# A change to a kernel

A Trainium2 kernel in Tile. Each change is traced through the code before it is run; then its result is given, and at the end why.

## The inputs

From the reference program:

~~~python
D_MODEL = 1024
BATCH = 1
SEQ = 1024
DEPTH = 1
DEC_BATCH = 8
DEC_SEQ = 16
PAST_LEN = 2048
CHUNK = 64
HEAD_DIM = 64
H_A = 8
H_B = 8
W_A = H_A * HEAD_DIM
W_B = H_B * HEAD_DIM
BAND_CHUNKS = 8
BAND_PAST = BAND_CHUNKS * CHUNK
BAND_LEN = BAND_PAST + CHUNK
MAX_REL = 128
Q_BLOCK = 128
PLE_DIM = 256
PEER_HEADS = 8
PEER_DK = 128
N_KEYS = 128
N_EXPERTS = N_KEYS * N_KEYS
PEER_TOPK = 16
PEER_TOKEN_BLOCK = 256
RMS_EPS = 1e-6
FORGET_BIAS_INIT = 3.0
IN_W = 3 * W_A + H_A + 3 * W_B + 2 * D_MODEL
IN_SPLITS = [int(s) for s in np.cumsum([W_A, W_A, W_A, H_A, W_B, W_B, W_B, D_MODEL])]
kernel_name = "fox_chunkband_peer_streaming_encoder"
~~~

The reference program's inputs, by name, type and shape:

~~~text
x_prompt: float32 [1, 1024, 1024]
x_sample: float32 [8, 16, 1024]
cache_a_k: float32 [1, 8, 2048, 8, 64]
cache_a_v: float32 [1, 8, 2048, 8, 64]
cache_a_logf: float32 [1, 8, 2048, 8]
cache_b_k: float32 [1, 8, 512, 8, 64]
cache_b_v: float32 [1, 8, 512, 8, 64]
p_prompt: float32 [1, 1, 1024, 256]
p_sample: float32 [1, 8, 16, 256]
g_mix: float32 [1, 1024]
w_in: float32 [1, 1024, 5128]
b_f: float32 [1, 8]
qn_a: float32 [1, 64]
kn_a: float32 [1, 64]
qn_b: float32 [1, 64]
kn_b: float32 [1, 64]
rel_bias_b: float32 [1, 8, 257]
w_up_a: float32 [1, 512, 1024]
w_up_b: float32 [1, 512, 1024]
w_out: float32 [1, 1024, 1024]
g_ffn: float32 [1, 1024]
peer_wq: float32 [1, 1024, 1024]
peer_subkeys: float32 [1, 8, 2, 128, 64]
peer_u: float32 [1, 16384, 1024]
peer_v: float32 [1, 16384, 1024]
g_ple: float32 [1, 1024]
w_ple_gate: float32 [1, 1024, 1024]
w_ple_proj: float32 [1, 256, 1024]
~~~

## The kernel

This version passes the check below. Parts that the changes do not touch are left out, as marked.

~~~python
from contextlib import ExitStack
from collections import deque
import concourse.bass as bass
import concourse.tile as tile
from concourse import mybir
from concourse.masks import make_identity
F32 = mybir.dt.float32
F32R = mybir.dt.float32r
BF = mybir.dt.bfloat16
I32 = mybir.dt.int32
U32 = mybir.dt.uint32
AF = mybir.ActivationFunctionType
OP = mybir.AluOpType
AX = mybir.AxisListType
PSUM = bass.MemoryType.PSUM
P = 128
D = 1024
NT = 9
# ... lines 19 to 26 left out
SM = 6
PB = (2, 2)
SETUP = -1500
SC = (16, 10, 8)
NH = (6, 5, 5)
RING = 5
GD = 2
# ... lines 34 to 42 stand in the diff
    nc = tc.nc
    top = ExitStack()
    def pool(stack, name, bufs=1, **kw):
        return stack.enter_context(tc.tile_pool(name=name, bufs=bufs, reuse_waits="tile", **kw))
    const = pool(top, "const")
    dram = pool(top, "dram", space=bass.MemoryType.DRAM)
    psb = psz = pss = psv = None
    wide = [0]
    def psum(stack, nb, nz, ns, w, nv=0):
        nonlocal psb, psz, pss, psv
# ... lines 53 to 55 left out
        psv = pool(stack, f"psv{nb}{nz}{w}", nv, space=PSUM) if nv else None
# ... lines 57 to 60 left out
    gat = steps = None
    def bank(name, w=512):
        return psb.tile([P, 512], F32, tag="b1", name=name)
    def zbank(name):
        return psz.tile([P, 512], F32, tag="z", name=name)
    def abank(name, i):
        return (zbank if i % 2 == 0 else bank)(name)
    def evac(out, in_):
        nc.scalar.copy(out, in_)
    ident = const.tile([P, P], F32, name="ident")
    make_identity(nc, ident)
    ident_b = const.tile([P, P], BF, name="ident_b")
    nc.vector.tensor_copy(ident_b, ident)
# ... lines 74 to 86 left out
    def const_loads():
        nc.sync.dma_start(qn, I["qn"])
        nc.vector.tensor_scalar(qn, qn, -0.125, None, op0=OP.mult)
        nc.sync.dma_start(kn, I["kn"].rearrange("(o a) c -> o a c", o=1).broadcast_to([P, 2, P]))
        nc.sync.dma_start(bfv, I["b_f"].rearrange("(o a) -> o a", o=1).broadcast_to([P, 8]))
        nc.sync.dma_start(rb0, I["rb0"].rearrange("(o a) -> o a", o=1).broadcast_to([P, 8]))
# ... lines 93 to 95 left out
    fr = ExitStack()
# ... lines 97 to 161 left out
    def wload(src, nk, w, name, extra=None, eng=None):
# ... lines 163 to 177 left out
    def mm3(out, lh, ll, ws, a=0, b=None, first=True, last=True):
        nk = len(ws)
        for k, (wh, wl) in enumerate(ws):
# ... lines 181 to 188 left out
    def transposed(aT, row, s0, name, scale=None):
# ... lines 190 to 203 left out
    def norm_phase(g, tiles, aT):
        rs = ExitStack()
        row = pool(rs, f"row{g}", 2, **({"side": "right"} if g == 0 else {}))
        xs = []
        for t in tiles:
            xs.append(row.tile([P, D], F32, tag="x", name=f"x{t}", bufs=len(tiles) if g == 0 else 2))
# ... lines 210 to 215 left out
        for n, t in enumerate(tiles):
# ... lines 217 to 221 left out
            nc.vector.scalar_tensor_tensor(sq, x, r, gm, op0=OP.mult, op1=OP.mult)
            transposed(aT, sq, n * P, f"n1{t}")
        rs.close()
    def attention_phase(g, tiles, aT, yT):
        st = ExitStack()
# ... lines 227 to 236 left out
        if dec is not None:
            with tc.high_priority(offset=SETUP):
# ... lines 239 to 242 left out
        def load_unit(u):
            br = u // 4
            ws = wload(I["wu"][u], 8, 384, f"wu{g}{u}", extra=I["wfl"] if u == UNITS[0] else None,
# ... lines 246 to 255 left out
            if br == 1:
                Dn = at.tile([P, 2, 256], F32, tag="Dn", name=f"Dn{g}{u}")
                nc.sync.dma_start(Dn, I["biasP"][u - 4])
                for h in range(2):
                    hh = 2 * (u - 4) + h
                    nc.vector.tensor_scalar(Dn[:, h, :], Dn[:, h, :], rb0[:, hh:hh + 1], -1.0,
                                            op0=OP.subtract, op1=OP.mult)
                    nc.vector.memset(Dn[0:64, h, 192:256], BIG)
            return ws, kT, vU, Dn
        def project(u, n, t, ws, kT, vU, Dn):
# ... lines 266 to 270 left out
            if u == UNITS[0]:
                nc.vector.tensor_tensor(fl[:, n, :], z[:, 384:392], bfv, op=OP.add)
            kq = at.tile([P, 256], F32, tag="kq", name=f"kq{nm}", bufs=3 if TS in tiles else 2)
            ss = small.tile([P, 8], F32, tag="ss", name=f"ssz{nm}")
            for h in range(4):
                nc.scalar.activation(kq[:, 64 * h:64 * h + 64], z[:, 64 * h:64 * h + 64], AF.Square, accum_out=ss[:, h:h + 1])
            r = rstd_of(ss[:, 0:4], 64, 4, f"kq{nm}")
            nc.vector.tensor_tensor(kq.rearrange("p (h c) -> p h c", h=4), z[:, 0:256].rearrange("p (h c) -> p h c", h=4),
# ... lines 279 to 285 stand in the diff
            elif t >= 4:
                rows = slice((t - 4) * P, (t - 3) * P)
                ko, vo, cu = O["kB"], O["vB"], u - 4
            else:
                ko = None
            if ko is not None:
                nc.sync.dma_start(ko[rows, cu * P:(cu + 1) * P], kq[:, 0:P])
                nc.sync.dma_start(vo[rows, cu * P:(cu + 1) * P], vt)
            tp = bank(f"tp{nm}")
            nc.tensor.transpose(tp[:, 0:P], kq[:, 0:P], ident)
            nc.tensor.transpose(tp[:, P:2 * P], kq[:, P:2 * P], ident)
            qp = at.tile([P, 2, P], F32, tag="qp", name=f"qp{nm}", bufs=2 * nts if TS in tiles else nts + 1)
            nc.gpsimd.memset(qp, 0.0)
            if t == TS:
                kTs = at.tile([P, P], F32, tag="kTs", name=f"kTs{nm}")
                nc.scalar.copy(kTs, tp[:, 0:P])
                q4 = qp.rearrange("p a c -> p (a c)").rearrange("p (b h i) -> p b h i", b=8, h=2)
                for h in range(2):
                    s = slice(64 * h, 64 * h + 64)
                    nc.scalar.activation(q4[s, :, h, :], tp[s, P:2 * P].rearrange("p (b i) -> p b i", i=16),
                                         AF.Copy, scale=qn[s, br:br + 1])
                pending.append(decode(u, br, qp, kTs, vU[:, slot[TS], :], n, at, dec, yT))
            else:
                nc.scalar.copy(kT[:, t * P:(t + 1) * P], tp[:, 0:P])
                for h in range(2):
                    s = slice(64 * h, 64 * h + 64)
                    nc.scalar.activation(qp[s, h, :], tp[s, P:2 * P], AF.Copy, scale=qn[s, br:br + 1])
                if g < len(GROUPS) - 1:
                    nc.sync.dma_start(kT_d[u, :, t * P:(t + 1) * P], kT[:, t * P:(t + 1) * P])
                    nc.sync.dma_start(v_d[u, :, t, :], vt)
                pending.append([lambda: prompt(g, u, br, t, n, qp, kT, vU, Dn, at, yT)])
# ... lines 317 to 322 left out
        last = []
        for u in UNITS:
            unit = load_unit(u)
            pending.clear()
            for n, t in enumerate(tiles):
                project(u, n, t, *unit)
                if u != UNITS[0]:
                    for f in last[n]:
                        f()
            last = order(list(pending))
            if u == UNITS[0]:
                logf(g, tiles, fl, at, dec)
        for l in last:
# ... lines 336 to 338 left out
    def logf(g, tiles, fl, at, dec):
# ... lines 340 to 345 left out
        nc.scalar.activation(u_, u_, AF.Exp, scale=-1.0)
# ... lines 347 to 386 left out
        if TS in tiles:
            i = tiles.index(TS)
            nc.sync.dma_start(lf_d, lT[0:8, i, :])
            cs = dec.tile([P, 2176], F32, tag="N", name="cs")
# ... lines 391 to 393 left out
            nc.vector.tensor_tensor_scan(cs[:, 0:2064], ones.broadcast_to([P, 2064]), cs[:, 0:2064], 0.0, op0=OP.mult, op1=OP.add)
            cS = dec.tile([P, 2064], F32R, name="cS", bufs=1)
            nc.scalar.copy(cS, cs[:, 0:2064])
            nc.vector.tensor_tensor(cS[64:128, :], cs[64:128, 0:2064], cS[64:128, :].bitcast(F32), op=OP.subtract)
            logf.cS = cS
    pmax = [0]
    def softmax_rows(N, n, nmin, at, name):
        p = at.tile([P, pmax[0]], F32, tag="p", name=f"p{name}", bufs=PB[pmax[0] > 512])
        sm = small.tile([P, 2], F32, tag="sm", name=f"sm{name}")
        nc.scalar.activation(p[:, 0:n], N, AF.Exp, bias=nmin, scale=-1.0, accum_out=sm[:, 0:1])
# ... lines 404 to 406 left out
    def prompt(g, u, br, t, n, qp, kT, vU, Dn, at, yT):
        nm = f"{g}{u}{t}"
        nk = t + 1 if br == 0 else min(t, 4) + 1
        k0 = t + 1 - nk
        W = nk * P
        po = bank(f"po{nm}")
        both = W <= 512 and wide[0] == 1024
        for h in range(2):
            if h == 0 or not both:
                N2 = sbank(f"N{nm}{h}")
            N = N2[:, 512 * h:512 * h + 512] if both else N2
            for c0 in range(0, W, 512):
                c1 = min(W, c0 + 512)
                last = c1 == W
                rhs = kT[:, k0 * P + c0:k0 * P + c1]
                if br == 0:
                    nc.tensor.matmul(N[:, c0:c1], qp[:, h, :], rhs, start=True, stop=False)
                    nc.tensor.matmul(N[:, c0:c1], sel_p[:, 2 * u + h:2 * u + h + 1].broadcast_to([P, P]), cP[:, c0:c1], start=False, stop=not last)
                    if last:
                        nc.tensor.matmul(N[:, W - P:W], ident_b, m_diag, start=False, stop=True)
                else:
                    corner = nk == 5 and c0 == 0
# ... lines 429 to 432 left out
            if br == 0:
                nc.vector.tensor_reduce(mn[:, 0:1], N[:, 0:W], axis=AX.X, op=OP.min)
                m = mn[:, 0:1]
            else:
                v = min(256, W)
                if W > v:
                    nc.vector.tensor_reduce(mn[:, 0:1], N[:, 0:W - v], axis=AX.X, op=OP.min)
                nc.vector.tensor_tensor_reduce(N[:, W - v:W], N[:, W - v:W], Dn[:, h, 256 - v:256], 1.0,
                                               mn[:, 0:1] if W > v else 3.0e38, OP.add, OP.min, mn[:, 1:2])
# ... lines 442 to 444 left out
            for j0 in range(0, nk, 4):
                j1 = min(nk, j0 + 4)
                ps = bank(f"pt{nm}{h}{j0}")
                for j in range(j0, j1):
                    nc.tensor.transpose(ps[:, (j - j0) * P:(j - j0 + 1) * P], p[:, j * P:(j + 1) * P], ident)
                evac(pT[:, j0:j1, :], ps[:, 0:(j1 - j0) * P].rearrange("p (j c) -> p j c", c=P))
# ... lines 451 to 456 stand in the diff
        L = 2048 if br == 0 else 512
        nj = L // P
        nk = nj + 1
        W = L + P
        q3 = qp.rearrange("p a c -> p (a c)").rearrange("p (b q) -> p b q", b=8)
        state = {}
        def scores(s):
            nm = f"d{u}{s}"
            N = dec.tile([P, 2176], F32, tag="N", name=f"N{nm}")
            mn = small.tile([P, 8], F32, tag="mnd", name=f"mn{nm}", bufs=2)
            kc = []
            for b4 in range(4):
                b = 4 * s + b4
                if br == 0:
                    parts = []
                    for q in range(4):
                        kt = dec.tile([P, 512], F32, tag="kc", name=f"kc{nm}{b4}{q}", bufs=KC)
                        nc.sync.dma_start(kt, I["kA"][b, uu, :, q * 512:(q + 1) * 512])
                        parts.append(kt)
                else:
                    kt = dec.tile([P, 512], F32, tag="kc", name=f"kc{nm}{b4}", bufs=KC)
                    nc.sync.dma_start(kt, I["kB"][b, uu])
                    parts = [kt]
                kc.append(parts)
            if br == 1:
                bs = dec.tile([P, 528], F32, tag="bs", name=f"bs{nm}", bufs=1)
                for b4 in range(4):
                    nc.sync.dma_start(bs[32 * b4:32 * b4 + 32, :], I["biasS"][2 * uu:2 * uu + 2].rearrange("h i c -> (h i) c"))
            nch = L // 512
            for q in range(nch + 1):
# ... lines 487 to 500 left out
                if br == 0:
                    nc.scalar.copy(N[:, q * 512:q * 512 + w], ps)
                    nc.vector.tensor_reduce(mn[:, q:q + 1], ps, axis=AX.X, op=OP.min)
                else:
# ... lines 505 to 507 left out
                    else:
                        nc.vector.tensor_tensor(o.rearrange("p (b j) -> p b j", j=16), ps.rearrange("p (b j) -> p b j", j=16),
                                                bs[:, 512:528].unsqueeze(1).broadcast_to([P, 8, 16]), op=OP.subtract)
                        nc.vector.tensor_reduce(mn[:, 0:1], N[:, 0:W], axis=AX.X, op=OP.min)
# ... lines 512 to 514 left out
            nc.scalar.activation(N[:, 0:W], N[:, 0:W], AF.Exp, bias=mn[:, 6:7] if br == 0 else mn[:, 0:1],
                                 scale=-1.0, accum_out=sm[:, 0:1])
            nc.vector.reciprocal(sm[:, 1:2], sm[:, 0:1])
            state[s] = (N, sm)
        def outputs(s):
# ... lines 520 to 522 left out
            for j0 in range(0, nk, 4):
                j1 = min(nk, j0 + 4)
                ps = bank(f"pt{nm}{j0}")
                for j in range(j0, j1):
                    nc.tensor.transpose(ps[:, (j - j0) * P:(j - j0 + 1) * P], N[:, j * P:(j + 1) * P], ident)
                evac(pT[:, j0:j1, :], ps[:, 0:(j1 - j0) * P].rearrange("p (j c) -> p j c", c=P))
            po = bank(f"po{nm}")
            for j0 in range(0, nk, 4):
                vcs = []
                for b4 in range(4):
                    if j0 == nj:
                        vcs.append(None)
                        continue
                    vc = dec.tile([P, 4, P], F32, tag="kc", name=f"vc{nm}{b4}{j0}", bufs=KC)
                    nc.sync.dma_start(vc, I["vA" if br == 0 else "vB"][4 * s + b4, uu, :, j0:j0 + 4, :])
                    vcs.append(vc)
                for j in range(j0, min(nk, j0 + 4)):
                    for b4 in range(4):
                        rhs = vcs[b4][:, j - j0, :] if j < nj else vU
                        nc.tensor.matmul(po[32 * b4:32 * b4 + 32, 0:P], pT[:, j, 32 * b4:32 * b4 + 32], rhs,
                                         start=j == 0, stop=j == nk - 1)
            ob = dec.tile([P, P], F32, tag="ob", name=f"ob{nm}")
            nc.scalar.mul(ob, po[:, 0:P], sm[:, 1:2])
            yd = bank(f"yd{nm}")
            nc.tensor.transpose(yd[:, 0:P], ob, ident)
            for h in range(2):
                src = yd[64 * h:64 * h + 64, 0:P].rearrange("p (b h i) -> p b h i", b=4, h=2)[:, :, h, :]
                dst = yT[64 * h:64 * h + 64, u, n * P + 64 * s:n * P + 64 * s + 64].rearrange("p (b i) -> p b i", i=16)
                nc.scalar.copy(dst, src)
        return [lambda: scores(0), lambda: scores(1), lambda: outputs(0), lambda: outputs(1)]
    h1_d = [dram.tile([P, D], F32, name=f"h1_d{t}") for t in range(NT)]
    n2_d = [dram.tile([P, D], F32, name=f"n2_d{t}") for t in range(NT)]
    rt_d = [dram.tile([3, P, P], F32, name=f"rt_d{t}") for t in range(NT)]
    DT = list(DENSE)
    TD = len(DT) * P
    NC = TD // 32
    G_d = dram.tile([NC, P, P, 32], F32, name="G_d")
    h2_d = [dram.tile([P, D], F32, name=f"h2_d{t}") for t in range(NT)]
    ge_d = dram.tile([len(PRE), P, TD], F32, name="ge_d")
    def merge_phase(g, tiles, ym, aT, yT):
        st = ExitStack()
        aTh, aTl = aT
        mr = pool(st, f"mr{g}", 1, side="right")
        m1 = ExitStack()
# ... lines 567 to 569 left out
        mrow = [mr.tile([P, D], F32, name=f"mr{g}{n}", bufs=1) for n in range(nts)]
        for cg in range(2):
            cs = slice(cg * 512, cg * 512 + 512)
            for br in range(2):
                ws = wload(I["wg"][cg, :, :, br * 512:br * 512 + 512], 8, 512, f"wg{g}{cg}{br}")
                up = mg.tile([P, 4, 512], F32, tag="up", name=f"up{g}{cg}{br}", bufs=2 if g < 2 else 1)
                nc.sync.dma_start(up, I["wup"][cg, :, 4 * br:4 * br + 4, :])
                for n, t in enumerate(tiles):
                    ns = slice(n * P, n * P + P)
# ... lines 579 to 588 stand in the diff
                        nc.vector.scalar_tensor_tensor(tg, tg, 1.0, pu, op0=OP.add, op1=OP.mult)
                        nc.vector.tensor_tensor(mrow[n][:, cs], mrow[n][:, cs], tg, op=OP.add)
        for n, t in enumerate(tiles):
            transposed(aT, mrow[n], n * P, f"mt{g}{t}", scale=0.5)
        m1.close()
        ym.close()
        wpools(st, f"o{g}", 512, 2, 6)
        mg = pool(st, f"mh{g}", 2)
        gf = mg.tile([P, D], F32, name=f"gf{g}", bufs=1)
        nc.sync.dma_start(gf, I["gv"][1:2, :].broadcast_to([P, D]))
        for cg in range(2):
            cs = slice(cg * 512, cg * 512 + 512)
            ws = wload(I["wout"][cg], 8, 512, f"wo{g}{cg}")
            for n, t in enumerate(tiles):
                ns = slice(n * P, n * P + P)
                xr = mg.tile([P, 512], F32, tag="xr", name=f"xr{g}{cg}{t}", bufs=3)
# ... lines 605 to 611 stand in the diff
            ss = small.tile([P, 8], F32, tag="ss", name=f"ss2{t}")
            nc.scalar.activation(n2, mrow[n], AF.Square, accum_out=ss[:, 0:1])
            r = rstd_of(ss[:, 0:1], D, 1, f"n2{t}")
            nc.vector.scalar_tensor_tensor(n2, mrow[n], r, gf, op0=OP.mult, op1=OP.mult)
            nc.sync.dma_start(n2_d[t], n2)
            transposed(aT, n2, n * P, f"n2t{g}{t}")
        st.close()
    def route_phase(g, tiles, aT, first=None):
        r2s = ExitStack()
        aTh, aTl = aT
        r2 = pool(r2s, f"r2{g}", 1, side="right")
        st = ExitStack()
        wpools(st, f"q{g}", 512, 2, 3)
        rt = pool(st, f"rt{g}", 2)
        if first is not None:
# ... lines 627 to 632 left out
        for p in range(2):
            nc.sync.dma_start(skbd[64 * p:64 * p + 64, :, P * p:P * p + P], I["sk"][p])
# ... lines 635 to 640 left out
        for h in range(8):
            sg = wst.tile([P, 8, P], F32, tag="st", name=f"wq{g}{h}s")
            nc.sync.dma_start(sg, I["wq"][h])
            hi = whl.tile([P, 8, P], F32R, tag="hi", name=f"wq{g}{h}h")
            lo = whl.tile([P, 8, P], F32R, tag="lo", name=f"wq{g}{h}l")
            nc.scalar.copy(hi, sg)
            lo_eng.tensor_tensor(lo, sg, hi.bitcast(F32), op=OP.subtract)
            qT = rt.tile([P, T], F32, tag="qT", name=f"qT{g}{h}")
            for s in range(nsp):
# ... lines 650 to 655 left out
                nc.scalar.copy(qT[:, c], ps[:, 0:Nw])
            for n, t in enumerate(tiles):
                ps = bank(f"sc{g}{h}{t}")
                nc.tensor.matmul(ps[:, 0:256], qT[:, n * P:(n + 1) * P], skbd[:, h, :], start=True, stop=True)
                sc = r2.tile([P, 256], F32, tag="sc", name=f"sc{g}{h}{t}", bufs=SC[g])
                nc.scalar.copy(sc, ps[:, 0:256])
                with tc.high_priority(offset=MID[g]):
# ... lines 663 to 667 left out
        with tc.high_priority(offset=MID[g]):
# ... lines 669 to 677 left out
    def route_tile(rt, iota16, tops, topi, nm, t):
        s4 = tops.rearrange("p (h q) k -> p h q k", q=2)
        cs = rt.tile([P, 8, 80], F32, tag="cs", name=f"cs{nm}")
        s1, s2 = s4[:, :, 0, :], s4[:, :, 1, :]
        nc.vector.tensor_tensor(cs[:, :, 0:64].rearrange("p h (a b) -> p h a b", b=8),
                                s1[:, :, 0:8].unsqueeze(3).broadcast_to([P, 8, 8, 8]),
                                s2[:, :, 0:8].unsqueeze(2).broadcast_to([P, 8, 8, 8]), op=OP.add)
        nc.vector.tensor_tensor(cs[:, :, 64:72], s1[:, :, 0:1].broadcast_to([P, 8, 8]), s2[:, :, 8:16], op=OP.add)
        nc.vector.tensor_tensor(cs[:, :, 72:80], s1[:, :, 8:16], s2[:, :, 0:1].broadcast_to([P, 8, 8]), op=OP.add)
        bv = rt.tile([P, 8, 16], F32, tag="bv", name=f"bv{nm}")
        bp = rt.tile([P, 8, 16], U32, tag="bp", name=f"bp{nm}")
        for h in range(8):
            topk16(bv[:, h, :], bp[:, h, :], cs[:, h, :])
# ... lines 691 to 694 left out
        nc.vector.tensor_reduce(sm, gt, axis=AX.X, op=OP.add)
        nc.vector.reciprocal(sm, sm)
        nc.vector.tensor_tensor(gt, gt, sm.unsqueeze(2).broadcast_to([P, 8, 16]), op=OP.mult)
# ... lines 698 to 706 left out
        nc.vector.tensor_scalar(e8, r, 8.0, 8.0, op0=OP.is_equal, op1=OP.mult)
        nc.vector.tensor_scalar(e9, r, 9.0, None, op0=OP.is_equal)
        ab = rt.tile([P, 2, P], BF, tag="ab", name=f"ab{nm}")
        nc.vector.scalar_tensor_tensor(tt, c, -1.0, e9, op0=OP.add, op1=OP.mult)
        nc.vector.tensor_tensor(r, r, tt, op=OP.add)
        nc.vector.tensor_tensor(ab[:, 0, :], r, e8, op=OP.subtract)
        nc.vector.tensor_tensor(tt, c, e9, op=OP.mult)
        nc.vector.tensor_tensor(tt, c, tt, op=OP.subtract)
        nc.vector.tensor_tensor(ab[:, 1, :], tt, e8, op=OP.add)
# ... lines 716 to 718 left out
        ij = rt.tile([P, 2, P], F32, tag="ij", name=f"ij{nm}", bufs=1)
        for q in range(2):
            for hf in range(2):
# ... lines 722 to 726 left out
                nc.vector.tensor_tensor(o4, o4, i4[:, 4 * hf:4 * hf + 4, q, :].unsqueeze(2).broadcast_to([P, 4, 16, 16]),
                                        op=OP.mult)
                for w in (8, 4, 2):
                    nc.vector.tensor_tensor(oh[:, :, 0:w], oh[:, :, 0:w], oh[:, :, w:2 * w], op=OP.add)
                nc.vector.tensor_tensor(ij[:, q, hs], oh[:, :, 0], oh[:, :, 1], op=OP.add)
        if t in DENSE:
            for k, src in enumerate((ij[:, 0, :], ij[:, 1, :], gt.rearrange("p h k -> p (h k)"))):
                nc.sync.dma_start(rt_d[t][k], src)
# ... lines 735 to 830 stand in the diff
        ga = pool(st, "pga", side="right")
        pl = pool(st, "pl", 2)
        wpools(st, "p", 512, 2, 5)
        TG = len(gtiles) * P
        aTg = (ga.tile([P, 8, TG], F32R, name="aTgh"), ga.tile([P, 8, TG], F32R, name="aTgl"))
        gp = pl.tile([P, D], F32, name="gp", bufs=1)
        nc.sync.dma_start(gp, I["gv"][2:3, :].broadcast_to([P, D]))
        wpp = pl.tile([P, 2, 2, 512], F32, name="wpp", bufs=1)
        nc.sync.dma_start(wpp, I["wpp"].rearrange("c p k n -> p c k n"))
        items = []
        for n, t in enumerate(gtiles):
            items.append((t, n, aTg, None))
        for n, t in enumerate(dtiles):
            items.append((t, n, aTd, yacc[n]))
        for t, n, aT, h2 in items:
            if h2 is None:
                h2 = hp.tile([P, D], F32, tag="s", name=f"h2{t}", bufs=3)
                nc.sync.dma_start(h2, h2_d[t])
            n3 = hp.tile([P, D], F32, tag="s", name=f"n3{t}", bufs=3)
            ss = small.tile([P, 8], F32, tag="ss", name=f"ss3{t}")
            nc.scalar.activation(n3, h2, AF.Square, accum_out=ss[:, 0:1])
            r = rstd_of(ss[:, 0:1], D, 1, f"n3{t}")
            nc.vector.scalar_tensor_tensor(n3, h2, r, gp, op0=OP.mult, op1=OP.mult)
            transposed(aT, n3, n * P, f"n3t{t}")
        for cg in range(2):
            cs = slice(cg * 512, cg * 512 + 512)
            ws = wload(I["wpg"][cg], 8, 512, f"wp{cg}")
            for t, n, aT, h2 in items:
                ns = slice(n * P, n * P + P)
                pT = pl.tile([P, 2, P], F32, tag="pT", name=f"ppT{cg}{t}")
                nc.sync.dma_start(pT, I["pT"][:, :, t * P:(t + 1) * P])
                if h2 is None:
                    hr = pl.tile([P, 512], F32, tag="hr", name=f"hr{cg}{t}")
                    nc.sync.dma_start(hr, h2_d[t][:, cs])
                else:
                    hr = h2[:, cs]
                zp = abank(f"zp{cg}{t}", items.index((t, n, aT, h2)) + cg)
                mm3(zp, aT[0][:, :, ns], aT[1][:, :, ns], ws)
                tg = pl.tile([P, 512], F32, tag="tg", name=f"tgp{cg}{t}")
                nc.scalar.activation(tg, zp, AF.Tanh, scale=0.5)
# ... lines 871 to 873 left out
                nc.vector.scalar_tensor_tensor(tg, tg, 1.0, pp, op0=OP.add, op1=OP.mult)
                nc.vector.scalar_tensor_tensor(hr, tg, 0.5, hr, op0=OP.mult, op1=OP.add)
                nc.sync.dma_start(O["y"][t * P:(t + 1) * P, cs], hr)
        st.close()
    def expand_phase():
        st = ExitStack()
        ex = pool(st, "ex", 2)
        W = 8
# ... lines 882 to 885 left out
        def prepare(t):
            src = ex.tile([P, 3, P], F32, tag="src", name=f"src{t}")
            nc.sync.dma_start(src, rt_d[t].rearrange("k p c -> p k c"))
            ps = bank(f"rT{t}")
            for k in range(3):
                nc.tensor.transpose(ps[:, k * P:(k + 1) * P], src[:, k, :], ident)
            rb = ex.tile([P, 2, P], BF, tag="rb", name=f"rb{t}")
            nc.scalar.copy(rb, ps[:, 0:2 * P].rearrange("p (k c) -> p k c", k=2))
            gT = ex.tile([P, P], F32, tag="gT", name=f"gT{t}")
            nc.scalar.copy(gT, ps[:, 2 * P:3 * P])
            return rb, gT
        ready = prepare(DT[0])
        for n, t in enumerate(DT):
            rb, gT = ready
            for c0 in range(0, P, W):
                if c0 % 32 == 0:
                    stage = ex.tile([P, P, 32], F32, tag="stage", name=f"stage{t}{c0}")
                cw = slice(c0, c0 + W)
                oa = ex.tile([P, P, W], BF, tag="oa", name=f"oa{t}_{c0}")
                ga = ex.tile([P, W, P], F32, tag="ga", name=f"ga{t}_{c0}")
                ob = ex.tile([P, W, P], F32, tag="obb", name=f"obb{t}_{c0}")
                nc.vector.tensor_tensor(oa, iota_i, rb[:, 0, cw].unsqueeze(1).broadcast_to([P, P, W]), op=OP.is_equal)
                nc.vector.tensor_tensor(ob, iota, rb[:, 1, cw].unsqueeze(2).broadcast_to([P, W, P]), op=OP.is_equal)
                if (c0 // W) % GD == 0:
                    nc.vector.tensor_tensor(ga, oa.rearrange("p i c -> p c i"),
                                            gT[:, cw].unsqueeze(2).broadcast_to([P, W, P]), op=OP.mult)
                else:
                    for c in range(W):
                        nc.scalar.mul(ga[:, c, :], oa[:, :, c], gT[:, c0 + c:c0 + c + 1])
                for b0 in range(0, W, 4):
                    pg = (bank if b0 % 8 == 0 else zbank)(f"pg{t}{c0}{b0}")
# ... lines 917 to 928 stand in the diff
    def split(out_h, out_l, src, eng):
        nc.scalar.copy(out_h, src)
        return eng.tensor_tensor(out_l, src, out_h.bitcast(F32), op=OP.subtract)
    def hidden(dn, ge, j, n2h, n2l, eng, pre=False):
        us = dn.tile([P, D], F32, tag="s", name=f"us{j}", bufs=3).rearrange("p (k i) -> p k i", k=8)
        nc.sync.dma_start(us, I["uT"][j])
        uh = dn.tile([P, 8, P], F32R, tag="uh", name=f"uh{j}")
        ul = dn.tile([P, 8, P], F32R, tag="ul", name=f"ul{j}")
        split(uh, ul, us, eng)
# ... lines 938 to 940 left out
        else:
            ps = [abank(f"hd{j}_{sp}", j % 3) for sp in range(nsp)]
# ... lines 943 to 947 left out
        for sp in range(nsp):
            nc.scalar.activation(ge[:, sp * Nw:(sp + 1) * Nw], ps[sp][:, 0:Nw], AF.Gelu_apprx_tanh)
    def hidden_phase(dn, n2h, n2l):
        with tc.high_priority(offset=FILL):
            for q, j in enumerate(PRE):
                ge = dn.tile([P, TD], F32, tag="ge", name=f"gp{j}")
                hidden(dn, ge, j, n2h, n2l, nc.gpsimd, True)
                nc.sync.dma_start(ge_d[q], ge)
    def dense_phase(hp, yacc, n2h, n2l):
        st = ExitStack()
        dn = pool(st, "dn", 2)
        GR = 4
        def weights(j):
# ... lines 961 to 964 left out
            ge = hp.tile([P, TD], F32, tag="ge", name=f"ge{j}")
            if j in PRE:
                nc.sync.dma_start(ge, ge_d[PRE.index(j)])
            else:
                hidden(hp, ge, j, n2h, n2l, nc.vector)
            ge3 = ge.rearrange("p (c t) -> p c t", t=32)
# ... lines 971 to 977 stand in the diff
            nc.sync.dma_start(vs, I["pv"][j * P:(j + 1) * P, :])
# ... lines 979 to 984 stand in the diff
                ns = slice(n * P, n * P + P)
                py = sbank(f"py{jn}{n}")
                for q, (vh, vl, wh, wl) in enumerate(grp):
                    a, z = q == 0, q == len(grp) - 1
                    for hf in range(2):
                        c = slice(512 * hf, 512 * hf + 512)
                        nc.tensor.matmul(py[:, c], wh[:, ns], vh[:, c], start=a, stop=False)
# ... lines 992 to 997 stand in the diff
            for q in range(j, j + GR):
                vs.append(values(q))
                if q + 1 < P:
                    ws.append(weights(q + 1))
            if j == 0:
                for n, t in enumerate(DT):
                    nc.sync.dma_start(yacc[n], h1_d[t])
# ... lines 1005 to 1007 left out
    def drain(g, tiles, aT):
        ym = ExitStack()
        ypp = pool(ym, f"yt{g}")
        yT = ypp.tile([P, 8, len(tiles) * P], F32, name=f"yT{g}")
        attention_phase(g, tiles, aT, yT).close()
        merge_phase(g, tiles, ym, aT, yT)
    def pair(stack, g, n, **kw):
        p = pool(stack, f"aT{g}", **kw)
# ... lines 1016 to 1023 stand in the diff
    psum(p0, 3, 2, 3, 512)
    for g, tiles in enumerate(GROUPS):
# ... lines 1026 to 1032 stand in the diff
            p0.close()
            psum(top, 2, 1, 2, 1024, 1)
        lo_eng = nc.gpsimd if g < 2 else nc.vector
        mine = ExitStack()
        new = pair(mine, g, len(tiles), side="right" if g % 2 else "left")
        if g == 0:
            norm_phase(g, tiles, new)
        else:
            r2s, res = route_phase(g - 1, GROUPS[g - 1], aT, lambda: norm_phase(g, tiles, new))
            r2s.close()
# ... lines 1043 to 1048 stand in the diff
    hp = pool(hs, "hp", 2)
# ... lines 1050 to 1061 stand in the diff
    hs.close()
    held.close()
    fr.close()
    top.close()
INS = {
    "x": (1152, 1024), "gv": (3, 1024), "wu": (8, 128, 8, 384), "wfl": (128, 8, 8), "qn": (128, 2), "kn": (2, 128),
    "b_f": (8,), "rb0": (8,), "biasP": (4, 128, 2, 256), "biasS": (8, 16, 528), "lfA": (64, 2048),
# ... lines 1069 to 1071 left out
    "pu": (16384, 1024), "pv": (16384, 1024), "uT": (128, 128, 8, 128),
}
OUTS = {"y": (1152, 1024), "kA": (1152, 512), "vA": (1152, 512), "lf": (8, 1152), "kB": (640, 512), "vB": (640, 512)}
def layout(i):
# ... lines 1076 to 1080 left out
    for br in range(2):
        o = 0 if br == 0 else 1544
        for u in range(4):
            s = slice(u * 128, u * 128 + 128)
            q, k, v = (w[:, o + 512 * j:o + 512 * j + 512][:, s] for j in range(3))
            units.append(np.concatenate([k, q, v], axis=1).reshape(8, 128, 384).transpose(1, 0, 2))
# ... lines 1087 to 1103 left out
    out = {
        "x": x, "gv": np.stack([a["g_mix"][0], a["g_ffn"][0], a["g_ple"][0]]),
        "wu": np.stack(units), "wfl": w[:, 1536:1544].reshape(8, 128, 8).transpose(1, 0, 2),
        "qn": np.stack([np.tile(a["qn_a"][0], 2), np.tile(a["qn_b"][0], 2)], axis=1),
# ... lines 1108 to 1112 left out
        "wg": np.stack([np.concatenate([cols(w[:, o + 512 * g:o + 512 * g + 512]) for o in (3080, 4104)], axis=2)
                        for g in range(2)]),
        "wup": np.stack([np.concatenate([cols(a[n][0][:, 512 * g:512 * g + 512]) for n in ("w_up_a", "w_up_b")], axis=1)
# ... lines 1116 to 1124 left out
def kernel(**inputs):
# ... lines 1126 to 1130 left out
    arrays, ins, outs = {}, {}, {}
    for k, shape in INS.items():
        arrays[f"in_{k}"] = lay[k]
        ins[k] = nc.dram_tensor(f"in_{k}", shape, F32, kind="ExternalInput").ap()
    for k, shape in OUTS.items():
        outs[k] = nc.dram_tensor(f"out_{k}", shape, F32, kind="ExternalOutput").ap()
# ... lines 1137 to 1150 left out
~~~

## The check

Each version is built for the chip and then run in the instruction-level simulator with its race detector on. The run must end, and the outputs must be finite and agree with the reference within bounds. A version can fail by a data race, a semaphore race, a deadlock, NaN or inf, wrong values, a read of memory that it has not written, or a refusal by the build. The simulator fills memory that was never written with NaN and refuses most reads of bytes that still belong to an earlier tile. Tile gives a tile its slot at its first write; tiles of one tag take their slots in the order in which the code first writes them, while other ready work may be reordered; a deadlock over slots is found when the kernel is built. The race detector takes semaphore waits and drains, with what follows from them, as order. Queue order serves between TensorE's matmuls and transposes, except in the row-tile case below; on another engine it does not order a compute instruction's write after an earlier compute instruction's read, whatever the distance. It also counts as data races, when nothing orders them, two engines on one PSUM bank and 32-partition quadrant, reads included; two matmuls from different row tiles of one tiling mode into one bank and quadrant; and two Pool instructions in which different Q7 cores both read or both write the same 16 partitions, the cores being counted from each operand's start partition. A wait on an engine's compute instruction covers its earlier compute instructions. Most reads of SBUF or PSUM bytes last written under another tensor's name are refused, padding included.

## Change 1, to the kernel above

~~~diff
--- before.py
+++ after.py
@@ -34,9 +34,8 @@
 SR = 2
 UNITS = (4, 0, 1, 5, 2, 6, 3, 7)
 LOW = -1000000
-PACE = ((0, 0, 0), (7, 4, 3), (7, 3, 3))
-PEXP = 2
-LAG = 2
+PACE = (0, 0.45, 0.5)
+LAG = 3
 FILL = -300000
 MID = (-500000, -500000, 0)
 def build(tc, I, O):
@@ -279,7 +278,8 @@
                                     r.unsqueeze(2).broadcast_to([P, 4, 64]), op=OP.mult)
             nc.vector.tensor_tensor(kq[:, 0:P], kq[:, 0:P], kn[:, br, :], op=OP.mult)
             vt = vU[:, slot[t], :]
-            gathers(PACE[g][0], nc.scalar.copy(vt, z[:, 256:384]))
+            nc.scalar.copy(vt, z[:, 256:384])
+            gathers(4.5)
             if br == 0:
                 rows = slice(t * P, (t + 1) * P)
                 ko, vo, cu = O["kA"], O["vA"], u
@@ -451,6 +451,7 @@
             for j in range(nk):
                 nc.tensor.matmul(po[64 * h:64 * h + 64, 0:P], vU[:, k0 + j, 64 * h:64 * h + 64], pT[:, j, :],
                                  start=j == 0, stop=j == nk - 1)
+            gathers(0.6 * nk)
         nc.scalar.copy(yT[:, u, n * P:(n + 1) * P], po[:, 0:P])
     def decode(u, br, qp, kTs, vU, n, at, dec, yT):
         uu = u % 4
@@ -579,10 +580,12 @@
                     zp = zbank(f"zg{g}{cg}{br}{t}")
                     mm3(zp, aTh[:, :, ns], aTl[:, :, ns], ws)
                     tg = mg.tile([P, 512], F32, tag="tg", name=f"tg{g}{cg}{br}{t}", bufs=3)
-                    gathers(PACE[g][1], nc.scalar.activation(tg, zp, AF.Tanh, scale=0.5))
+                    nc.scalar.activation(tg, zp, AF.Tanh, scale=0.5)
+                    gathers(5.5)
                     pu = bank(f"pu{g}{cg}{br}{t}")
                     for k in range(4):
                         nc.tensor.matmul(pu, yT[:, 4 * br + k, ns], up[:, k, :], start=k == 0, stop=k == 3)
+                    gathers(3.5)
                     if br == 0:
                         nc.vector.scalar_tensor_tensor(mrow[n][:, cs], tg, 1.0, pu, op0=OP.add, op1=OP.mult)
                     else:
@@ -605,7 +608,8 @@
                 nc.sync.dma_start(xr, I["x"][t * P:(t + 1) * P, cs])
                 zp = abank(f"zo{g}{cg}{t}", n + cg)
                 mm3(zp, aTh[:, :, ns], aTl[:, :, ns], ws)
-                gathers(PACE[g][2], nc.vector.tensor_tensor(mrow[n][:, cs], zp, xr, op=OP.add))
+                nc.vector.tensor_tensor(mrow[n][:, cs], zp, xr, op=OP.add)
+                gathers(5.5)
         for n, t in enumerate(tiles):
             nc.sync.dma_start(h1_d[t], mrow[n])
             n2 = mg.tile([P, D], F32, tag="n2", name=f"n2{g}{t}", bufs=4)
@@ -735,96 +739,117 @@
             return None
         gi = gat.tile([P, P], I32, tag="gi", name=f"gi{t}", bufs=5)
         gg = gat.tile([P, P], F32, tag="gg", name=f"gg{t}", bufs=5)
-        gf = gat.tile([P, P], F32, tag="gf", name=f"gf{t}", bufs=5)
-        nc.vector.scalar_tensor_tensor(gf, ij[:, 1, :], 128.0, ij[:, 0, :], op0=OP.mult, op1=OP.add)
-        nc.vector.tensor_copy(gi, gf)
+        nc.vector.scalar_tensor_tensor(gi, ij[:, 1, :], 128.0, ij[:, 0, :], op0=OP.mult, op1=OP.add)
         nc.vector.tensor_copy(gg, gt.rearrange("p h k -> p (h k)"))
-        return gi, gg, gf
+        return gi, gg
+    route = {}
+    held_by = {}
+    def pin(ins):
+        return tc.keep_in_program_order(ins)
     def gathered(name, src, ap):
         r = gat.tile([P, D], F32, tag="ring", name=name, bufs=RING)
-        nc.gpsimd.indirect_dma_start(out=r, out_offset=None, in_=I[src],
-                                     in_offset=bass.IndirectOffsetOnAxis(ap=ap, axis=0))
+        pin(nc.gpsimd.indirect_dma_start(out=r, out_offset=None, in_=I[src],
+                                         in_offset=bass.IndirectOffsetOnAxis(ap=ap, axis=0)))
         return r
-    route = {}
-    wpad = []
-    def wide_weights():
-        wpad.append(gat.tile([P, 32, 32], F32, name="wpad", bufs=1))
-        nc.gpsimd.memset(wpad[0], 0.0)
-    def u_steps(t):
-        gi, gg, gf = route[t]
-        n2 = gat.tile([P, D], F32, tag="gn2", name=f"gn2{t}", bufs=1)
-        nc.sync.dma_start(n2, n2_d[t])
-        hid = gat.tile([P, P], F32, tag="hid", name=f"hid{t}", bufs=1)
-        for k in range(P):
-            r = gathered(f"u{t}_{k}", "pu", gi[:, k:k + 1])
-            def use(r=r, k=k):
-                with tc.high_priority(offset=LOW):
-                    nc.vector.scalar_tensor_tensor(r, r, 1.0, n2, op0=OP.mult, op1=OP.mult, accum_out=hid[:, k:k + 1])
-                if k == P - 1:
-                    nc.scalar.activation(hid, hid, AF.Gelu_apprx_tanh)
-                    nc.vector.tensor_tensor(hid, hid, gg, op=OP.mult)
-                    ps = bank(f"wT{t}")
-                    nc.tensor.transpose(ps[:, 0:P], hid, ident)
-                    w = gat.tile([P, P], F32, tag="wT", name=f"wTs{t}", bufs=2)
-                    nc.scalar.copy(w, ps[:, 0:P])
-                    route[t] = route[t] + (w,)
-            yield use
-    def v_steps(t):
+    def u_step(t, k):
+        gi, gg = route[t]
+        if k == 0:
+            n2 = gat.tile([P, D], F32, tag="gn2", name=f"gn2{t}", bufs=1)
+            nc.sync.dma_start(n2, n2_d[t])
+            held_by["u", t] = n2, gat.tile([P, P], F32, tag="hid", name=f"hid{t}", bufs=2)
+        n2, hid = held_by["u", t]
+        r = gathered(f"u{t}_{k}", "pu", gi[:, k:k + 1])
+        return lambda: pin(nc.vector.scalar_tensor_tensor(r, r, 1.0, n2, op0=OP.mult, op1=OP.mult,
+                                                          accum_out=hid[:, k:k + 1]))
+    def weights_of(t):
+        hid = held_by["u", t][1]
+        pin(nc.scalar.activation(hid, hid, AF.Gelu_apprx_tanh))
+        pin(nc.vector.tensor_tensor(hid, hid, route[t][1], op=OP.mult))
+    def indices_of(t):
+        gf = gat.tile([P, P], F32, tag="gf", name=f"gf{t}", bufs=1)
+        pin(nc.vector.tensor_copy(gf, route[t][0]))
         ps = bank(f"gT{t}")
-        nc.tensor.transpose(ps[:, 0:P], route[t][2], ident)
-        ix = gat.tile([P, P], I32, tag="ix", name=f"ix{t}", bufs=2)
-        nc.scalar.copy(ix, ps[:, 0:P])
-        for k in range(P):
-            r = gathered(f"v{t}_{k}", "pv", ix[:, k:k + 1])
-            def use(r=r, k=k):
-                c, m = divmod(k, 32)
-                wp = wpad[0]
-                if m == 0:
-                    nc.scalar.copy(wp.rearrange("p a b -> p (a b)")[:, 0:1024:33], route[t][3][:, 32 * c:32 * c + 32])
-                    v_steps.acc = psv.tile([P, 512], F32, tag="acc", name=f"acc{t}{c}")
-                    v_steps.h = gat.tile([P, 256], F32, tag="hq", name=f"hq{t}{c}", bufs=2)
-                    nc.sync.dma_start(v_steps.h, h1_d[t][32 * c:32 * c + 32, :].rearrange("m (q d) -> q m d", q=4))
-                acc, h = v_steps.acc, v_steps.h
-                for q in range(4):
-                    nc.tensor.matmul(acc[32 * q:32 * q + 32, 0:256], wp[:, m, :], r[:, 256 * q:256 * q + 256],
-                                     start=m == 0, stop=m == 31)
-                if m == 31:
-                    nc.vector.tensor_tensor(h, h, acc[:, 0:256], op=OP.add)
-                    nc.sync.dma_start(h2_d[t][32 * c:32 * c + 32, :].rearrange("m (q d) -> q m d", q=4), h)
-            yield use
-    def in_turn(*parts):
-        live = list(parts)
-        while live:
-            for p in list(live):
-                x = next(p, None)
-                if x is None:
-                    live.remove(p)
-                else:
-                    yield x
-    def all_steps():
-        wide_weights()
+        pin(nc.tensor.transpose(ps[:, 0:P], gf, ident))
+        held_by["x", t] = gat.tile([P, P], I32, tag="ix", name=f"ix{t}", bufs=2)
+        pin(nc.scalar.copy(held_by["x", t], ps[:, 0:P]))
+    def turned_of(t):
+        ps = bank(f"wT{t}")
+        pin(nc.tensor.transpose(ps[:, 0:P], held_by["u", t][1], ident))
+        held_by["w", t] = gat.tile([P, P], F32, tag="wT", name=f"wTs{t}", bufs=1)
+        pin(nc.scalar.copy(held_by["w", t], ps[:, 0:P]))
+    def v_step(t, k):
+        if k == 0:
+            held_by["y", t] = gat.tile([P, D], F32, tag="gya", name=f"gya{t}", bufs=1)
+            nc.sync.dma_start(held_by["y", t], h1_d[t])
+        ya, hid = held_by["y", t], held_by["u", t][1]
+        r = gathered(f"v{t}_{k}", "pv", route[t][0][:, k:k + 1])
+        def use():
+            pin(nc.vector.scalar_tensor_tensor(ya, r, hid[:, k:k + 1], ya, op0=OP.mult, op1=OP.add))
+            if k == P - 1:
+                nc.sync.dma_start(h2_d[t], ya)
+        return use
+    def t_step(t, k):
+        r = gathered(f"t{t}_{k}", "pv", held_by["x", t][:, k:k + 1])
+        c, m = divmod(k, 32)
+        def use():
+            if "p" not in held_by:
+                held_by["p"] = gat.tile([P, 32, 32], F32, name="wpad", bufs=1)
+                nc.gpsimd.memset(held_by["p"], 0.0)
+            wp = held_by["p"]
+            if m == 0:
+                pin(nc.scalar.copy(wp.rearrange("p a b -> p (a b)")[:, 0:1024:33],
+                                   held_by["w", t][:, 32 * c:32 * c + 32]))
+                h = gat.tile([P, 256], F32, tag="hq", name=f"hq{t}{c}", bufs=2)
+                nc.sync.dma_start(h, h1_d[t][32 * c:32 * c + 32, :].rearrange("m (q d) -> q m d", q=4))
+                held_by["a"] = psv.tile([P, 512], F32, tag="acc", name=f"acc{t}{c}"), h
+            acc, h = held_by["a"]
+            for q in range(4):
+                pin(nc.tensor.matmul(acc[32 * q:32 * q + 32, 0:256], wp[:, m, :], r[:, 256 * q:256 * q + 256],
+                                     start=m == 0, stop=m == 31))
+            if m == 31:
+                nc.vector.tensor_tensor(h, h, acc[:, 0:256], op=OP.add)
+                nc.sync.dma_start(h2_d[t][32 * c:32 * c + 32, :].rearrange("m (q d) -> q m d", q=4), h)
+        return use
+    def plan():
+        def run(f, t, a=0, b=P):
+            return [(f, t, k) for k in range(a, b)]
+        def mixed(x, y):
+            out = []
+            n = max(len(x), len(y))
+            for i in range(0, n, 2):
+                for z in (x, y):
+                    out += z[i * len(z) // n // 2 * 2:(i + 2) * len(z) // n // 2 * 2] if i + 2 < n else z[i * len(z) // n // 2 * 2:]
+            return out
         a, b, c, d, e = GT
-        yield from u_steps(a)
-        yield from in_turn(v_steps(a), u_steps(b))
-        yield from u_steps(c)
-        yield from v_steps(b)
-        yield from in_turn(v_steps(c), u_steps(d))
-        yield from in_turn(v_steps(d), u_steps(e))
-        yield from v_steps(e)
+        head = lambda f, t, xs: xs[:8] + [(f, t)] + xs[8:]
+        ahead = lambda t, xs: xs[:10] + [(weights_of, t)] + xs[10:18] + [(indices_of, t), (turned_of, t)] + xs[18:]
+        s = run(u_step, a)
+        s += ahead(a, run(u_step, b, 0, 64)) + mixed(run(t_step, a), run(u_step, b, 64))
+        s += ahead(b, run(u_step, c, 0, 72)) + run(t_step, b)
+        s += run(u_step, c, 72)
+        s += head(weights_of, c, run(u_step, d, 0, 32)) + mixed(run(v_step, c), run(u_step, d, 32))
+        s += head(weights_of, d, run(u_step, e, 0, 32)) + mixed(run(v_step, d), run(u_step, e, 32))
+        s += [(weights_of, e), (indices_of, e), (turned_of, e)] + run(t_step, e)
+        return iter(s)
     waiting = deque()
-    def gathers(n, after=None):
-        gathers.n += n
-        with ExitStack() as e:
-            if after is not None:
-                e.enter_context(tc.issue_after(after.ins))
-            for _ in range(n):
-                use = next(steps, None)
-                if use is not None:
-                    waiting.append(use)
-                if waiting and (use is None or len(waiting) > LAG):
-                    waiting.popleft()()
-                if not waiting:
-                    break
+    def next_gather():
+        x = next(steps, None)
+        while x is not None and len(x) == 2:
+            x[0](x[1])
+            x = next(steps, None)
+        if x is not None:
+            gathers.n += 1
+            waiting.append(x[0](*x[1:]))
+        if waiting and (x is None or len(waiting) > LAG):
+            waiting.popleft()()
+    def gathers(us):
+        gathers.due += us * gathers.rate
+        while gathers.due >= 2 and steps is not None:
+            gathers.due -= 2
+            next_gather()
+            next_gather()
+    gathers.due = gathers.rate = 0
+    steps = None
     gathers.n = 0
     def ple_phase(hp, gtiles, dtiles, yacc, aTd):
         st = ExitStack()
@@ -917,12 +942,12 @@
                     for c in range(4):
                         nc.tensor.matmul(pg[:, c * P:(c + 1) * P], ga[:, b0 + c, :], ob[:, b0 + c, :], start=True, stop=True)
                     o = (c0 + b0) % 32
-                    last = nc.scalar.copy(stage[:, :, o:o + 4].rearrange("p j t -> p t j"), pg.rearrange("p (t j) -> p t j", t=4))
+                    nc.scalar.copy(stage[:, :, o:o + 4].rearrange("p j t -> p t j"), pg.rearrange("p (t j) -> p t j", t=4))
                 if c0 == 64 and n + 1 < len(DT):
                     ready = prepare(DT[n + 1])
                 if c0 % 32 == 32 - W:
                     nc.sync.dma_start(G_d[4 * n + c0 // 32], stage)
-                gathers(PEXP, last)
+                gathers(2)
         st.close()
     nsp = -(-TD // 512)
     Nw = TD // nsp
@@ -971,7 +996,8 @@
             nc.vector.tensor_tensor(ge3, ge3, gj, op=OP.mult)
             wh = dn.tile([P, TD], F32R, tag="wh", name=f"wh{j}", bufs=5)
             wl = dn.tile([P, TD], F32R, tag="wl", name=f"wl{j}", bufs=5)
-            gathers((j + 1) * left[0] // P - j * left[0] // P, split(wh, wl, ge, nc.vector))
+            split(wh, wl, ge, nc.vector)
+            gathers(0.35)
             return wh, wl
         def values(j):
             vs = dn.tile([P, D], F32, tag="s", name=f"vs{j}", bufs=SR)
@@ -979,6 +1005,7 @@
             vh = dn.tile([P, D], F32R, tag="vh", name=f"vh{j}", bufs=4)
             vl = dn.tile([P, D], F32R, tag="vl", name=f"vl{j}", bufs=4)
             split(vh, vl, vs, nc.vector)
+            gathers(0.25)
             return vh, vl
         def down(grp, jn):
             for n in range(len(DT)):
@@ -992,6 +1019,7 @@
                         nc.tensor.matmul(py[:, c], wh[:, ns], vl[:, c], start=False, stop=False)
                         nc.tensor.matmul(py[:, c], wl[:, ns], vh[:, c], start=False, stop=z)
                 nc.vector.tensor_tensor(yacc[n], yacc[n], py, op=OP.add)
+                gathers(0.4)
         ws = [weights(0)]
         for j in range(0, P, GR):
             vs = []
@@ -1016,8 +1044,6 @@
         return tuple(p.tile([P, 8, n * P], F32R, name=f"aT{q}{g}") for q in "hl")
     GT = [t for g in GROUPS for t in g if t not in DENSE]
     gs = ExitStack()
-    steps = iter(())
-    left = [0]
     held = ExitStack()
     aT = None
     p0 = ExitStack()
@@ -1026,7 +1052,7 @@
         last = g == len(GROUPS) - 1
         if g == 1:
             gat = pool(gs, "gat", side="right")
-            steps = all_steps()
+            steps = plan()
             p0.close()
             psum(p0, 3, 2, 2, 512, 1)
         if last:
@@ -1043,6 +1069,7 @@
             held.close()
             route.update(res)
         held, aT = mine, new
+        gathers.rate = PACE[g]
         drain(g, tiles, aT)
     de = ExitStack()
     hs = ExitStack()
@@ -1050,12 +1077,14 @@
     r2s, res = route_phase(2, GROUPS[2], aT)
     hidden_phase(hp, *aT)
     r2s.close()
+    gathers.rate = 1
     expand_phase()
     dp = pool(de, "dp")
     yacc = [dp.tile([P, D], F32, name=f"yacc{t}") for t in DT]
-    left[0] = 2 * P * len(GT) - gathers.n
+    gathers.rate = (2 * P * len(GT) - gathers.n) / P
     dense_phase(hp, yacc, *aT)
-    gathers(9999)
+    while waiting:
+        next_gather()
     gs.close()
     ple_phase(hp, GT, DT, yacc, aT)
     de.close()
~~~

### Trace

1. The hunks in order.
 - Constants: PACE becomes three rates, PEXP goes, LAG goes from 2 to 3.
 - `project`: the copy of vt is bare, followed by `gathers(4.5)`.
 - `prompt`: adds `gathers(0.6 * nk)` per head.
 - `merge_phase`: `gathers(5.5)`, `gathers(3.5)` and `gathers(5.5)`, without `issue_after`.
 - Route results: gi is written directly as I32; the gf tile with bufs=5 goes, and the route entry is (gi, gg).
 - Gather machinery: generators become a list of tuples. Tags ring, gn2, hid (bufs 2), gf (1), ix (2), wT (1), gya (1, new), hq (2) and acc are touched, and instructions are pinned.
 - `expand_phase`, `weights`, `values`, `down`: `gathers` with a share.
 - Driver: `plan()`, rates per phase, and a closing `while waiting: next_gather()`.

2. Is the integer output of gi exact? `nc.vector.scalar_tensor_tensor(gi, ij[:, 1, :], 128.0, ij[:, 0, :], ...)` gives at most 127*128+127 = 16383. The Vector engine computes in fp32 and, as the Trainium skill's VectorE page states, is exact below 2^24. The stored value is a whole number, so the conversion changes nothing.

3. Does every step get issued? GT holds 5 tiles and DT 4 (NT = 9), so there are 2*128*5 = 1280 gathers. In the dense phase one j contributes 0.35 + 0.25, and a group of four contributes 4*0.4 = 1.6 through `down`, or 0.4 per j. The sum is 1.0 per j, times 128, times (1280 - n)/128, which is the remainder. A fractional leftover is covered by `while waiting: next_gather()`: as long as steps remain, a call appends one and pops one, so waiting stays at three. When steps are exhausted, it pops until empty. Completeness holds.

4. Does a tile's route exist when its first step is built? The second tile is first needed at step 128 and the third at 384 (128 + 64 + 128 + 64). The old order had the same thresholds: u(a) 128, then v(a) with u(b) 256. Group membership is left out, so the old pace cannot be compared exactly. With about three tiles per group, group 1 issues roughly 180 and group 2 roughly 200 under the new rates, against about 234 and 222 before. The new pace reaches each threshold no earlier on that estimate.

5. Can the ring run out? `gathered` writes a ring tile when the step is built. At most LAG + 1 = 4 are unconsumed before `if waiting and (x is None or len(waiting) > LAG)` pops one. RING is 5. The oldest use is always emitted before a sixth tile needs its slot, and the pinned order agrees with that.

6. gn2 has one slot, and `u_step(b, 0)` emits its DMA while the uses of u(a) 125 to 127 are still queued. Does this form a cycle? The DMA is not pinned. The pinned gather of u(b,0) does not read n2, so the uses of tile a can run, free the slot and let the DMA go. No edge returns.

7. gya has one slot, for c and then d. `v_step(d, 0)` is built after 32 steps of u(e), so v(c)'s final `nc.sync.dma_start(h2_d[t], ya)` is already emitted. Its reads of `hid` also come before u(e)'s first write, since waiting is first in, first out. hid slots alternate: a 0, b 1, c 0, d 1, e 0. Each earlier owner's last reader is emitted before the new first write.

8. The accumulators of `t_step`: four matmuls write `acc[32*q:32*q+32, 0:256]` in separate quadrants, with start at m == 0 and stop at m == 31. wp is [P,32] per m, and only diagonal entries differ from zero, which `[:, 0:1024:33]` writes after the memset. m = 0 writes column 0 and m = 31 writes flat 1023. The pinned copy into wp for the next c is a tracked write after the matmuls' reads. This closes.

9. The two-element entries need a closer look. `next_gather` does `while x is not None and len(x) == 2: x[0](x[1])`, so `weights_of` is emitted at once, while waiting still holds the last LAG = 3 uses. Has every column of hid been written by then?
 - Tile a: `ahead` puts `weights_of` after 10 steps of u(b). Ten further calls pop the three queued uses of a. Covered.
 - Tile b: the last steps before are `mixed(..., run(u_step, b, 64))`, then 10 steps of u(c). Covered.
 - Tile c: `run(u_step, c, 72)`, then `head` places it after 8 steps of u(d). Covered, since 8 exceeds 3.
 - Tile d: after 8 steps of u(e). Covered.
 - Tile e: `s += [(weights_of, e), (indices_of, e), (turned_of, e)] + run(t_step, e)` follows `mixed(run(v_step, d), run(u_step, e, 32))` with no step in between.

10. The end of that mix by hand: len(x) = 128, len(y) = 96, n = 128. At i = 126 the first slice begins at 126*128//128//2*2 = 126, giving v(d,126) and v(d,127). The second begins at 126*96//128 = 94, then 94//2*2 = 94, giving entries 94 and 95, which are u(e,126) and u(e,127). After the call for u(e,127), one use is popped, and waiting is [v(d,127), u(e,126), u(e,127)].

11. The next call takes (weights_of, e) before popping anything. It emits `nc.scalar.activation(hid, hid, AF.Gelu_apprx_tanh)` over all 128 columns. Columns 126 and 127 are written only by `accum_out=hid[:, k:k + 1]` in the two queued uses, which come later in the program. The dependency tracker sees a read before those writes, so it orders the writes after the read. Those columns of hid(e) are in the slot that hid(c) used, so the bytes still belong to an earlier tile. In the same call `turned_of(e)` transposes the incomplete hid.

12. Could timing save it? Waiting shrinks below three only when `x is None`, after all steps, and t(e) is still ahead. The entry is reached exactly once whatever the rates, so the condition is independent of pacing.

13. The remaining places, briefly. SBUF growth in gat is gya +4 KiB and hid +0.5 KiB, against gf -2 KiB and wT -0.5 KiB. The total cannot be formed from the printed lines. Whether `keep_in_program_order` has further limits is not printed.

14. Weighing: the early read of hid(e) columns 126 and 127 is certain on every schedule. The space total is only an open possibility, and no race was found. The forecast is that the simulator will refuse the Gelu's read of hid for the last gathered tile, as bytes this tile has not written.

Verdict before the run: it reads memory that it has not written, or goes out of bounds (chance of passing: 4 in 100).

### Result

The version read memory that it had not written, or went out of bounds.

~~~text
RuntimeError: Attempt to read data for sbuf tensor hid3_27554 (id: 4144) accessed memory that's potentially conflicting with
  - hid1_16361 (line 759, 
~~~

## Trying a fix

Steps 9 to 11 found it. `hid3` is likely hid(e) and `hid1` likely hid(c), sharing one slot; line 759 is the allocation of `hid1`. Message cut there. `weights_of` must follow three further steps, yet `turned_of` must precede the first `t_step` use.

~~~diff
--- before.py
+++ after.py
@@ -830,5 +830,5 @@
         s += head(weights_of, c, run(u_step, d, 0, 32)) + mixed(run(v_step, c), run(u_step, d, 32))
         s += head(weights_of, d, run(u_step, e, 0, 32)) + mixed(run(v_step, d), run(u_step, e, 32))
-        s += [(weights_of, e), (indices_of, e), (turned_of, e)] + run(t_step, e)
+        s += [(indices_of, e)] + run(t_step, e, 0, LAG) + [(weights_of, e), (turned_of, e)] + run(t_step, e, LAG)
         return iter(s)
     waiting = deque()
~~~

Steps t(e,0) to t(e,2) pop v(d,127), u(e,126) and u(e,127), so the Gelu reads 128 written columns. Those gathers need only ix(e). The use of t(e,0) pops after `turned_of` has set wT(e). Gather count and tiles stay unchanged, with at most four live rows in RING = 5. A later fault in the last tile, hidden until now, is the remaining risk. Chance of passing: 85 in 100.

The patched version passed the check.

The run confirms the order at tile e; the patched version was not run on a chip. The patch cures the fault and adds no more order than needed. As in change 1, no gather step stands between `weights_of` and `turned_of` at tile e. That hid(e) takes the slot of hid(c) follows from the order of `plan` and the two slots of `hid`; only the match of the numbers, 3 in `hid3` to e and 1 in `hid1` to c, rests on the left-out groups. The fixed 8 in `head` would be too few for a LAG above 8, and the fixed 10 in `ahead` for a LAG above 10.

## Why change 1 failed

The rule comes from the check: most reads of bytes that still belong to an earlier tile are refused. Where an entry that `next_gather` runs at once reads bytes that queued uses write, those uses must have been popped before it.

The old kernel ran the Gelu inside the use of `k == P - 1`, after every other column's use, so the delay queue could not put it ahead of a write.

By the code, a chip would also be harmed (not run): the Gelu would read tile c's old weights in those two columns, and `turned_of` copies what is made of them before the real sums are written.

The trace in hindsight. The forecast was right, and steps 9 to 11 decided it. Step 4's "roughly 180" and "roughly 200" rest on unprinted group membership; the old 234 and 222 recount correctly for three tiles per group. Step 13's space total could not be formed; the simulator message shows that the build fitted this version, and the patched version keeps the same buffers.

To carry over. When work moves out of the last queued use into entries that run at once, count how many uses the delay queue still holds at each such entry, above all where no further step stands between producer and entry.
